# A change to a kernel

A Trainium2 kernel in raw Bass. Each change is traced through the code before it is run; then its result is given, and at the end why.

## The inputs

From the reference program:

~~~python
D_MODEL = 1024
BATCH = 1
SEQ = 1024
DEPTH = 1
CTX_LEN = 256
GRID_W = 64
GLA_HEADS = 4
GLA_DK = 128
GLA_DV = 256
GLA_KW = GLA_HEADS * GLA_DK
GLA_VW = GLA_HEADS * GLA_DV
GATE_RANK = 16
GATE_NORM = 16.0
CHUNK = 64
ROPE_BASE = 10000.0
POOL_WINDOWS = (2, 4, 8, 16)
POOL_GROUPS = 4
POOL_W = D_MODEL
POOL_GW = POOL_W // POOL_GROUPS
EPS = 1e-6
IN_SPLITS = (GLA_KW, GLA_KW, GLA_VW, GLA_VW, GATE_RANK, GATE_RANK, POOL_W, POOL_W, D_MODEL, D_MODEL)
D_IN = 2 * GLA_KW + 2 * GLA_VW + 2 * GATE_RANK + 2 * POOL_W + 2 * D_MODEL
HEAD_DIM = 64
N_HEADS = D_MODEL // HEAD_DIM
N_FOX_HEADS = N_HEADS // 2
N_SB_HEADS = N_HEADS - N_FOX_HEADS
FOX_WIDTH = N_FOX_HEADS * HEAD_DIM
SB_WIDTH = N_SB_HEADS * HEAD_DIM
MIX_WIDTH = FOX_WIDTH + SB_WIDTH
IN_COLS = 3 * FOX_WIDTH + N_FOX_HEADS + 3 * SB_WIDTH
D_FF = ((8 * D_MODEL // 3 + 127) // 128) * 128
CONV_WIDTH = 3
BLOCK_Q = 128
_drawn_inputs = setup_inputs
def setup_inputs(seed=0):
    out = dict(first_inputs(seed))
    for name, value in second_inputs(seed + 1).items():
        if name != "x":
            out[name + "_2"] = value
    return out
def setup_inputs(seed=0):
    import zlib
    import numpy as np
    out = dict(_drawn_inputs(seed))
    spreads = {}
    factors = {'b_mod': 3.776, 'conv_b_2': 5.013}
    for name, (base, spread) in spreads.items():
        noise = np.random.default_rng([zlib.crc32(name.encode()), seed]).standard_normal(out[name].shape)
        drawn = base * np.exp(spread * noise) if base else spread * noise
        out[name] = __import__('jax').numpy.asarray(drawn.astype(out[name].dtype))
    for name, factor in factors.items():
        out[name] = (out[name] * factor).astype(out[name].dtype)
    return out
~~~

## The kernel

This version passes the check below. Parts that the changes do not touch are left out, as marked.

~~~python
import numpy as np
import concourse.bass as bass
from concourse import mybir
F32 = mybir.dt.float32
F32R = mybir.dt.float32r
BF16 = mybir.dt.bfloat16
U8 = mybir.dt.uint8
U16 = mybir.dt.uint16
ALU = mybir.AluOpType
ACT = mybir.ActivationFunctionType
AX = mybir.AxisListType
P = 128
D = 1024
KT = D // P
T = 1024
TT = T // P
TC = 256
NB = 512
EPS = 1e-6
HEADS, DK, DV = 4, 128, 256
# ... lines 21 to 23 left out
CH = 128
# ... lines 25 to 33 left out
HD = 64
# ... lines 35 to 37 left out
DFF = 2816
FT = DFF // P
# ... lines 40 to 59 left out
GLA_JOBS = 10
# ... lines 61 to 67 left out
J_FFN = J_OUT2 + KT
# ... lines 69 to 71 left out
        self.known, self.at, self.n, self.loop, self.sems = known, {}, {}, {}, {}
# ... lines 73 to 76 left out
    def mark(self, engine, name, ins, turn=None):
        ins.then_inc(self.sems[engine], 1)
        self.n[engine] += 1
        key = (engine, name) if turn is None else (engine, name, turn)
        assert key not in self.at, key
        self.at[key] = (self.n[engine], self.loop.get(engine))
        return ins
    def value(self, engine, name, turn=None):
# ... lines 85 to 88 left out
        if (engine, name) not in table:
# ... lines 90 to 94 left out
        before, per = self.known.get(loop, (0, 1))
        return before + (n - before) + turn * per
    def wait(self, eng, engine, name, turn=None):
        if type(turn) is int and turn < 0:
            return
        eng.wait_ge(self.sems[engine], self.value(engine, name, turn))
    def wait_last(self, eng, engine, names, turn=None):
        self.wait(eng, engine, max(names, key=lambda name: self.value(engine, name, 0)), turn)
# ... lines 103 to 107 left out
        self.before = self.n[engine]
# ... lines 109 to 111 left out
        self.at[self.loop[engine]] = (self.before, per)
# ... lines 113 to 115 left out
def program(nc, a, out, known):
    base = (nc.sbuf_base + 511) // 512 * 512
    KB = 1024
    END = 229344 - base
    def sb(name, off, shape, dt=F32):
        return nc.alloc_sbuf_tensor_at(name, shape, dt, offset=base + off)[tuple(slice(None) for _ in shape)]
    H = [sb("H_hi", 0, [P, KT, T], F32R), sb("H_lo", 32 * KB, [P, KT, T], F32R)]
# ... lines 123 to 128 left out
    ident = sb("ident", C0 + 1152, [P, P])
# ... lines 130 to 138 left out
    W0 = C0 + 4608
# ... lines 140 to 144 left out
    G = [nc.alloc_psum_tensor(f"G{s}", [P, 2 * NB], F32)[:, :] for s in range(2)]
    S2 = nc.alloc_psum_tensor("S2", [P, 2 * NB], F32)[:, :]
    U2 = nc.alloc_psum_tensor("U2", [P, 2 * NB], F32)[:, :]
# ... lines 148 to 154 left out
    sem = nc.alloc_semaphore
    w_landed = [sem("w_landed0"), sem("w_landed1")]
    w_hi_made, w_ready, gemm_done = sem("w_hi_made"), sem("w_ready"), sem("gemm_done")
    S = Steps(known)
    S.start(nc, ("pe", "act", "dve", "pool"))
    engines = {"pe": nc.tensor, "act": nc.scalar, "dve": nc.vector, "pool": nc.gpsimd}
    def passes(slot, mov, tiles, dst, n_cols=T, late=None):
        return products((w_hi[:, slot], w_lo[:, slot]), mov, tiles, dst, n_cols, late)
    def products(weights, mov, tiles, dst, n_cols, late=None):
        (whi, wlo), (hi, lo) = weights, mov
# ... lines 165 to 188 left out
        dst, src = w_hi[:, slot, 0:kt, :], w_raw[:, slot, 0:kt, :]
# ... lines 190 to 201 left out
    def settle(eng, turn=None):
# ... lines 203 to 217 left out
        at = o = (o + step - 1) // step * step
# ... lines 219 to 237 left out
    rstd = take("x_rstd", [P, TT])
# ... lines 239 to 274 left out
    SLOTS = len(pre_w)
# ... lines 276 to 284 left out
        at = GLA_JOBS * (n - 1) if n < 5 else GLA_JOBS * ((n - 5) // 2) + 2 + (n - 5) % 2
# ... lines 286 to 296 left out
        hi, raw = pre_w[j % SLOTS][0][:, 0:kt, :], pre_raw[j % SLOTS][:, 0:kt, :]
# ... lines 298 to 309 left out
        (hi, lo), raw = (t[:, 0:kt, :] for t in pre_w[j % SLOTS]), pre_raw[j % SLOTS][:, 0:kt, :]
# ... lines 311 to 337 left out
    with nc.Block() as block:
# ... lines 339 to 662 left out
            def do(name, ins):
                S.mark("dve", name, ins)
                S.wait(v, "dve", name)
# ... lines 666 to 1171 left out
        def _(v):
            def me(name, h):
                S.wait(v, "dve", name, h)
# ... lines 1175 to 1257 left out
            for h in range(HEADS):
# ... lines 1259 to 1266 left out
                for d in range(2):
                    for i in range(4):
                        S.wait(v, "pe", f"updates {d}{i}", h)
                        for n in range(2):
# ... lines 1271 to 1273 left out
                            to = c + 1 if d == 0 else c - 1
# ... lines 1275 to 1305 left out
        X2 = take("x2", [P, KT, T])
        gs, bs = take("tiles_in", [P, 2, T]), take("tiles_made", [P, 2, T])
# ... lines 1308 to 1325 left out
        def low_parts(j0, first, pairs, kt=KT):
# ... lines 1327 to 1337 left out
        def low_part(eng, parts, k):
            return eng.tensor_tensor(parts[1][:, k, :], parts[1][:, k, :].bitcast(F32), parts[0][:, k, :].bitcast(F32), ALU.subtract)
# ... lines 1340 to 1431 left out
            def do(name, ins):
                S.mark("dve", name, ins)
                return name
            def me(name, turn=None):
                S.wait(v, "dve", name, turn)
# ... lines 1437 to 1472 left out
        TILES, STEPS, SHIFT = 2 * TT, 2 * TT * 2 * HEADS, 2
# ... lines 1474 to 1542 left out
        for half in range(2):
# ... lines 1544 to 1548 left out
        def over_features(dst, src):
            for n in range(2):
                mm = nc.tensor.matmul(dst[n], ones, src[:, n * NB:(n + 1) * NB], start=True, stop=True)
            return mm
        def halves_of(pair):
            return [pair[:, 0:NB], pair[:, NB:2 * NB]]
        def blocks_of(bank, w):
            return bank[:, 0:w * P].rearrange("p (b t) -> p b t", t=P)
        def own_rows(hh):
            return slice(HD * hh, HD * hh + HD)
        def other_rows(hh):
# ... lines 1560 to 1566 stand in the diff
            return par[:, R0["fn"] + k:R0["fn"] + k + 1]
        def read_of(k):
# ... lines 1569 to 1575 stand in the diff
        AREA = W0 + 64 * KB
        s0 = J_FFN % 2
# ... lines 1578 to 1584 left out
        summed = {"S1": sb("up_sum_1", hole(0, 6), [P, PAIRS_OF, P]), "S2": sb("up_sum_2", hole(1, 6), [P, PAIRS_OF, P])}
        summed |= {n: sb(f"up_sum_{n}", SLOT_AT[n][1], [P, PAIRS_OF, P]) for n in ("S3", "S4")}
        up_raw = [sb("up_raw0", 64 * KB, [P, 2, KT, P]), sb("up_raw1", AREA + 32 * KB, [P, 2, KT, P])]
        first_product = sb("first_product", AREA + 48 * KB, [P, NB])
        u2, u3 = sb("sum_u2", AREA, [P, NB]), sb("sum_u3", AREA + 2 * KB, [P, NB])
        un = sb("up_normed", AREA + 8 * KB, [P, 2, T])
# ... lines 1591 to 1596 stand in the diff
        def raw_loaded(eng, p):
            eng.wait_ge(raw_landed[p % 2], 32 * (p // 2) + 32)
        def slab_free(eng, p, name):
            if p:
                S.wait(eng, "pe", f"product {name}", p - 1)
            elif name in ("S2", "S1"):
                eng.wait_ge(gemm_done, J_FFN - 1)
            elif name in ("S3", "22"):
                eng.wait_ge(gemm_done, J_FFN)
        def slab_source(p, name):
            return summed[name] if name[0] == "S" else raw_part(p, name)
        def slab_high(eng, p, name):
            slab_free(eng, p, name)
            if name[0] == "S":
                S.wait(eng, "pool", f"made {name}", p)
            else:
                raw_loaded(eng, p)
            S.mark("act", f"high {name}", eng.activation(slot_hi[name], slab_source(p, name), ACT.Copy), p)
# ... lines 1615 to 1618 left out
        OUT_ORDER = (0, 2, 4, 6, 1, 3, 5, 7)
        EARLY_PAIRS = [(G[1], G[0], U2)[k % 3] for k in range(KT)]
        LATE_PAIRS = [(U2, G[1], G[0])[i % 3] for i in range(KT - 2)] + [G[1], U2]
# ... lines 1622 to 1636 left out
        def late_made(eng, i):
            if i % 2:
                eng.wait_ge(gemm_done, J_OUT2 + HEADS + i // 2 + 1)
            else:
                S.wait(eng, "pe", "out2 late", i)
# ... lines 1642 to 1698 left out
        def _(pe):
# ... lines 1700 to 1724 left out
            def piece(q, p):
                h, part = divmod(p, 3)
# ... lines 1727 to 1735 left out
                cols = slice(half * NB, half * NB + NB)
# ... lines 1737 to 1745 left out
            def scores(g):
# ... lines 1747 to 1759 left out
                for b in range((w + NB - 1) // NB):
                    cols = slice(b * NB, min(w, (b + 1) * NB))
# ... lines 1762 to 1774 left out
            def values(g):
                _, hh, tt = tile_of(g)
                r, at = g // TILES, g % 4 * HD
# ... lines 1778 to 1830 left out
            def parts(w_at, tiles, pair, lows=None):
# ... lines 1832 to 1877 left out
        def _(act):
# ... lines 1879 to 2005 left out
            S.wait(act, "pe", "sb spread")
# ... lines 2007 to 2010 left out
            S.wait(act, "pe", "fox spread")
# ... lines 2012 to 2014 left out
            for m in range(2, HEADS):
                parts_high(m)
# ... lines 2017 to 2057 stand in the diff
                S.mark("dve", name, ins, turn)
                return name
            def me(name, turn=None):
                S.wait(v, "dve", name, turn)
# ... lines 2062 to 2072 left out
            def diagonals(name, dst, rstd):
# ... lines 2074 to 2090 left out
            def evac(q, h):
# ... lines 2092 to 2104 left out
                cols = slice(half * NB, half * NB + NB)
# ... lines 2106 to 2133 left out
                    do("first", v.tensor_tensor_reduce(out=p, in0=(masked_sums if mask_in_sums(g) else fsum[hh])[:, 0:w], in1=Z[g % 2][:, 0:w], scale=1.0, scalar=1e30,
                                                       op0=ALU.add, op1=ALU.min, accum_out=mn[:, g % 2, :]), g)
# ... lines 2136 to 2140 left out
                    do("first", v.tensor_tensor_scan(left[:, T - w:T][:, ::-1], n_[:, 0:w][:, ::-1], n_[:, 0:w], 1.0, ALU.mult, ALU.bypass), g)
# ... lines 2142 to 2211 left out
            for k in range(KT):
# ... lines 2213 to 2215 left out
                if k == 0:
                    S.wait(v, "act", "sb spread")
# ... lines 2218 to 2225 left out
            do("out2 zero", v.memset(S2, 0.0))
            me("out2 zero")
# ... lines 2228 to 2271 stand in the diff
        LAST_F = FFN_GROUPS[LAST][1] - 1
        LAST_FT = FFN_GROUPS[LAST][0]
        ROWS = range(LAST_F + 1)
        AHEAD = 3
# ... lines 2276 to 2282 stand in the diff
        yr = [sb("y_rows0", W0 + 12 * KB, [P, D]), sb("y_rows1", W0 + 16 * KB, [P, D])]
        xr = [sb("x_rows0", W0 + 20 * KB, [P, D]), sb("x_rows1", W0 + 24 * KB, [P, D])]
        orow = [sb("out_rows0", W0 + 40 * KB, [P, D]), sb("out_rows1", W0 + 44 * KB, [P, D])]
        squared = sb("rows_squared", W0 + 48 * KB, [P, 2, NB])
        rows_landed, fin_landed = [sem(f"down_rows_landed{f}") for f in ROWS], sem("final_row_landed")
        tile_landed, x3_landed = [sem(f"act_landed{k}") for k in range(KT)], [sem(f"x3_landed{k}") for k in range(KT)]
# ... lines 2289 to 2295 left out
        row_raw = [sb(f"row_raw{f}", at[1], [P, D]) for f, at in enumerate(ROW_AT)]
        BANK = [G[1][:, 0:NB], G[1][:, NB:T], G[0][:, 0:NB], G[0][:, NB:T]]
# ... lines 2298 to 2304 stand in the diff
            if name in ("12", "S4"):
                return H[x][:, 2 * j + 1, tokens[0 if name == "12" else 1]]
# ... lines 2307 to 2309 left out
        def group_tile(jj):
            g, k = divmod(jj, KT)
            return (H, A)[g % 2], KT * g + k
# ... lines 2313 to 2315 left out
        def _(sp):
# ... lines 2317 to 2325 left out
            def store_act(p):
                S.wait(sp, "dve", "act made", p)
                sp.dma_start(act_d[p], made[:, p % 2, :]).then_inc(act_stored[p % 2], 16)
            def load_tile(t):
                (_, low), f = group_tile(t)
                act_in_memory(sp, f)
                sp.dma_start(low[:, t % KT, :].bitcast(F32), act_d[f]).then_inc(tile_landed[t % KT], 16)
# ... lines 2333 to 2346 left out
            S.wait(sp, "pe", "product 12", END_P)
            for t in range(6):
                load_tile(t)
            S.wait(sp, "pool", "low S1", END_P)
            load_tile(6)
            load_tile(7)
            store_act(END_P - 1)
            def load_x3(k):
# ... lines 2355 to 2373 stand in the diff
                        load_row(f)
                    for f in ROWS:
                        load_tile(2 * KT + f)
            sp.wait_ge(gemm_done, J_DOWN + DOWN_JOBS)
# ... lines 2378 to 2387 left out
        def _(g_):
            def made_sum(p, name, first, second, op):
                if name in ("S3", "S4"):
                    slab_free(g_, p, name)
                else:
                    S.wait(g_, "pool", f"low {name}", p - 1)
                S.mark("pool", f"made {name}", g_.tensor_tensor(summed[name], first, second, op), p)
# ... lines 2395 to 2419 stand in the diff
                low(p, "S4")
                low(p, "12")
# ... lines 2422 to 2443 stand in the diff
                    row_low(jj - KT - 2)
            row_low(4)
            row_low(5)
        @block.tensor
# ... lines 2448 to 2455 stand in the diff
                    for w, x in ((slot_hi, 0), (slot_hi, 1), (slot_lo, 0)):
# ... lines 2457 to 2492 stand in the diff
                product(p, "S2")
                S.wait(pe, "dve", "value sum", p - 1)
                product(p, "S1")
                S.wait(pe, "dve", "u2", p)
                product(p, "S3")
                S.wait(pe, "dve", "gate first", p)
                product(p, "22")
            def down(jj, freed):
                j = J_DOWN + jj
                parts, _ = group_tile(jj)
                pe.wait_ge(w_ready, j + 1)
                S.wait(pe, *freed)
                slot, dst = j % 2, G[(j + 1) % 2]
# ... lines 2506 to 2512 stand in the diff
                                           start=k == 0 and w is w_hi and m is parts[0], stop=k == KT - 1 and w is w_lo)
                mm.then_inc(gemm_done, 1)
# ... lines 2515 to 2545 left out
            for t in range(AHEAD + 1, TT):
# ... lines 2547 to 2551 left out
                else:
                    rows(t, ROWS[:3], [0])
                    turned(t)
                    rows(t, ROWS[3:], [0])
# ... lines 2556 to 2563 stand in the diff
                S.mark("act", "first product", act.activation(first_product, bank_of(p, 0), ACT.Copy), p)
            def tap(p, m):
                S.wait(act, "dve", ("gate half", "value half")[m], p)
                S.wait(act, "dve", "act made", p - 1)
                if m == 0:
                    S.wait(act, "act", "silu", p - 1)
                elif p == 0:
                    S.wait(act, "act", "rstd copied")
                k = p + m * FT
                S.mark("act", f"tap {m}", act.activation(y[m], un[:, m, :], ACT.Identity, bias=conv_col(0, k), scale=conv_col(3, k)), p)
            def silu(p):
                S.wait(act, "dve", "conv 0", p)
                S.wait(act, "dve", "act made", p - 1)
                S.mark("act", "silu", act.activation(silu_g, y[0], ACT.Silu), p)
            def tile_high(t):
                parts, _ = group_tile(t)
                act.wait_ge(tile_landed[t % KT], 16 * (t // KT) + 16)
                S.mark("act", "tile hi", act.activation(parts[0][:, t % KT, :], parts[1][:, t % KT, :].bitcast(F32), ACT.Copy), t)
            def down_high(jj):
                j = J_DOWN + jj
                split_hi(act, j, j % 2, j // 2 + 1)
# ... lines 2585 to 2634 stand in the diff
                    tile_high(KT + jj - 2)
# ... lines 2636 to 2647 left out
            for t in range(TT):
# ... lines 2649 to 2658 left out
                S.wait(act, "dve", f"rstd {t}")
                S.mark("act", f"staged {t}", act.activation(orow[t % 2][:, halves[0]], orow[t % 2][:, halves[0]], ACT.Identity, scale=rN[:, t:t + 1]))
        @block.vector
        def _(v):
            def do(name, ins, turn=None):
                S.mark("dve", name, ins, turn)
# ... lines 2665 to 2713 stand in the diff
                me("u3", p)
                S.wait(v, "act", "tap 1", p - 1)
                do("value first", v.tensor_tensor(un[:, 1, tokens[1]], u3, bank_of(p, 3), ALU.subtract), p)
            def value_first(p):
                S.wait(v, "pe", "product 22", p)
                do("value sum", v.tensor_tensor(un[:, 1, tokens[0]], u3, bank_of(p, 0), ALU.add), p)
                me("value sum", p)
                me("value first", p)
                do("value half", v.tensor_tensor(un[:, 1, :], un[:, 1, :], rt, ALU.mult), p)
            def conv(p, m):
                S.wait(v, "act", f"tap {m}", p)
                k, x, dst = p + m * FT, un[:, m, :], y[m]
                do(f"near {m}", v.scalar_tensor_tensor(dst[:, 1:T], x[:, 0:T - 1], conv_col(2, k), dst[:, 1:T], ALU.mult, ALU.add), p)
                me(f"near {m}", p)
                do(f"conv {m}", v.scalar_tensor_tensor(dst[:, 2:T], x[:, 0:T - 2], conv_col(1, k), dst[:, 2:T], ALU.mult, ALU.add), p)
            def product_made(p):
                S.wait(v, "act", "silu", p)
                me("conv 1", p)
# ... lines 2732 to 2753 stand in the diff
                value_first(p)
            gate_first(END_P)
            conv(END_P - 1, 1)
# ... lines 2757 to 2771 stand in the diff
                if jj < KT:
                    v.wait_ge(x3_landed[k], 16)
                v.wait_ge(gemm_done, J_DOWN + jj + 1)
# ... lines 2775 to 2800 left out
def slabs(w, cols, r0=0, kt=KT):
# ... lines 2802 to 2838 left out
    half = np.array([1, 2, 4, 8])[:, None]
# ... lines 2840 to 2862 left out
    _, steps = write_down({})
    nc, _ = write_down(steps)
    return run(nc, [arrays], core_ids=[0]).results[0]["out"]
~~~

## The check

Each version is built for the chip and then run in the instruction-level simulator with its race detector on. The run must end, and the outputs must be finite and agree with the reference within bounds. A version can fail by a data race, a semaphore race, a deadlock, NaN or inf, wrong values, a read of memory that it has not written, or a refusal by the build. The simulator fills memory that was never written with NaN and refuses most reads of bytes that still belong to an earlier tile.

## Change 1, to the kernel above

~~~diff
--- before.py
+++ after.py
@@ -1560,7 +1560,7 @@
             return own_rows(1 - hh)
         tokens = (slice(0, NB), slice(NB, T))
         x3_d, act_d = scratch("x3_d", (KT, P, T)), scratch("act_d", (FT, P, T))
-        x3_stored, raw_landed = [sem("x3_stored0"), sem("x3_stored1")], [sem("up_landed0"), sem("up_landed1")]
+        x3_stored, raw_landed = [sem(f"x3_stored{k}") for k in range(KT)], [sem("up_landed0"), sem("up_landed1")]
         act_stored = [sem("act_stored0"), sem("act_stored1")]
         PAIRS_OF = KT // 2
         def ffn_gain(k):
@@ -1569,7 +1569,7 @@
             return tokens[0] if k % 2 == 0 else slice(0, T)
         T_raw = sb("sums_raw", W0 + 32 * KB, [P, 4, PAIRS_OF, NB])
         T_hi, T_lo = sb("sums_hi", W0, [P, 4, PAIRS_OF, NB], F32R), sb("sums_lo", W0 + 32 * KB, [P, 4, PAIRS_OF, NB], F32R)
-        x_last = sb("x_last_scaled", W0 + 8 * KB, [P, 2, NB])
+        TERM_AT = (3, 2, 0, 1)
         def hole(x, k):
             return (32 * x + 4 * k + 2) * KB
         SPAN = 2 * KB
@@ -1591,6 +1591,11 @@
         silu_g = sb("silu_gate", AREA + 16 * KB, [P, T])
         made = sb("made", AREA + 24 * KB, [P, 2, T])
         UP_ORDER = ("11", "S4", "12", "S2", "S1", "S3", "22")
+        def sums_high(i, js):
+            S.mark("act", f"sums' high part {i} {js.start}", nc.scalar.activation(T_hi[:, TERM_AT[i], js], T_raw[:, TERM_AT[i], js], ACT.Copy))
+        def sums_low(i, js):
+            S.wait(nc.vector, "act", f"sums' high part {i} {js.start}")
+            S.mark("dve", f"sums' low part {i} {js.start}", nc.vector.tensor_tensor(T_lo[:, TERM_AT[i], js], T_raw[:, TERM_AT[i], js], T_hi[:, TERM_AT[i], js].bitcast(F32), ALU.subtract))
         def raw_part(p, name):
             m, half = int(name[0]) - 1, int(name[1]) - 1
             return up_raw[p % 2][:, m, :, :].rearrange("p (j e) c -> p j e c", e=2)[:, :, half, :]
@@ -2017,41 +2022,48 @@
                 for k in (2 * m - 4, 2 * m - 3):
                     S.wait(act, "dve", "fox normed", k)
                     S.mark("act", "fox hi", act.activation(A[0][:, k, :], fox[:, k, :], ACT.Copy), k)
-            def scaled_high(k):
-                act.wait_ge(x3_stored[k % 2], 16 * (k // 2) + 16)
+            def high(k, cols, name, turn=None):
+                S.mark("act", name, act.activation(H[0][:, k, cols], X2[:, k, cols], ACT.Identity, scale=ffn_gain(k)), turn)
+            def scaled(k):
+                act.wait_ge(x3_stored[k], 16)
+                S.wait(act, "dve", "out2 lo", k)
                 S.mark("act", "x3 scaled", act.activation(X2[:, k, :], X2[:, k, :], ACT.Identity, scale=ffn_gain(k)), k)
-                S.wait(act, "act", "x3 scaled", k)
-                S.mark("act", "out2 hi", act.activation(H[0][:, k, read_of(k)], X2[:, k, read_of(k)], ACT.Copy), k)
             parts_high(HEADS)
             parts_high(HEADS + 1)
             for i, k in enumerate(OUT_ORDER):
                 if i in (2, 4):
                     parts_high(HEADS + i // 2 + 1)
+                if i == 7:
+                    for name in ("S1", "S2"):
+                        slab_high(act, 0, name)
+                    S.wait(act, "dve", "sums 0", 3)
+                    sums_high(0, slice(3, 4))
+                    S.wait(act, "dve", "sums 1", 2)
+                    sums_high(1, slice(0, 3))
+                    S.wait(act, "dve", "out2 last 1")
+                    high(k, tokens[1], "out2 last hi 1")
+                    S.wait(act, "dve", "sums 1", 3)
+                    sums_high(1, slice(3, 4))
+                    S.wait(act, "dve", "out2 last 0")
+                    high(k, tokens[0], "out2 last hi 0")
+                else:
+                    S.wait(act, "dve", "out2 job", k)
+                act.dma_start(x3_d[k], X2[:, k, :]).then_inc(x3_stored[k], 16)
+                if i == 7:
+                    S.wait(act, "pe", "product 11", 0)
+                    S.mark("act", "first product", act.activation(first_product, G[1][:, 0:NB], ACT.Copy), 0)
+                if i:
+                    S.wait(act, "dve", "out2 sum", OUT_ORDER[i - 1])
+                S.mark("act", "out2 square", act.activation(bs[:, 1, :], X2[:, k, :], ACT.Square), k)
+                if i < 7:
+                    high(k, read_of(k), "out2 hi", k)
+                if 2 <= i < 6:
+                    scaled(OUT_ORDER[i - 2])
                 if i == 6:
                     for name in ("11", "S4", "12"):
                         slab_high(act, 0, name)
-                    S.wait(act, "dve", "sums 1 to 0")
-                    S.mark("act", "sums' high part 1", act.activation(T_hi[:, 2, 0:1], T_raw[:, 2, 0:1], ACT.Copy), 0)
-                if i == 7:
-                    for name in ("S1", "S2"):
-                        slab_high(act, 0, name)
-                if i:
-                    scaled_high(OUT_ORDER[i - 1])
-                if i == 5:
-                    S.wait(act, "dve", "sums 0 of", KT // 2 - 1)
-                    S.mark("act", "sums' high part 0", act.activation(T_hi[:, 3], T_raw[:, 3], ACT.Copy))
-                if i < KT - 1:
-                    S.wait(act, "dve", "out2 job", k)
-                else:
-                    for n in (1, 0):
-                        S.wait(act, "dve", f"out2 last {n}")
-                        S.mark("act", f"out2 last hi {n}", act.activation(H[0][:, k, tokens[n]], X2[:, k, tokens[n]], ACT.Identity, scale=ffn_gain(k)))
-                    for n in (1, 0):
-                        S.mark("act", f"x3 last scaled {n}", act.activation(x_last[:, n, :], X2[:, k, tokens[n]], ACT.Identity, scale=ffn_gain(k)))
-                act.dma_start(x3_d[k], X2[:, k, :]).then_inc(x3_stored[k % 2], 16)
-                if i:
-                    S.wait(act, "dve", "out2 sum", OUT_ORDER[i - 1])
-                S.mark("act", "out2 square", act.activation(bs[:, 1, :], X2[:, k, :], ACT.Square), k)
+                    S.wait(act, "dve", "sums 0", 2)
+                    sums_high(0, slice(0, 3))
         @block.vector
         def _(v):
             def do(name, ins, turn=None):
@@ -2228,44 +2240,42 @@
             def first_sums(j):
                 S.wait(v, "act", "x3 scaled", 2 * j)
                 x = X2[:, 2 * j, :]
-                if j >= 2:
-                    do("sums 1 begun", v.tensor_tensor(T_raw[:, 2, j, :], x[:, tokens[0]], x[:, tokens[1]], ALU.subtract), j)
-                do("sums 0 of", v.tensor_tensor(T_raw[:, 3, j, :], x[:, tokens[0]], x[:, tokens[1]], ALU.subtract), j)
+                do("sums 0", v.tensor_tensor(T_raw[:, TERM_AT[0], j, :], x[:, tokens[0]], x[:, tokens[1]], ALU.subtract), j)
             def second_sums(j):
-                S.wait(v, "act", "x3 scaled", 2 * j + 1)
-                me("sums 0 of", j)
-                do(f"sums 1 to {j}", v.tensor_tensor(T_raw[:, 2, j, :], X2[:, 2 * j + 1, tokens[1]], T_raw[:, 3, j, :], ALU.add))
-            def out2_low(k):
-                S.wait(v, "act", "out2 hi", k)
-                do("out2 lo", v.tensor_tensor(H[1][:, k, read_of(k)], X2[:, k, read_of(k)], H[0][:, k, read_of(k)].bitcast(F32), ALU.subtract), k)
-            for i, k in enumerate(OUT_ORDER):
-                if i:
-                    out2_low(OUT_ORDER[i - 1])
+                k = 2 * j + 1
+                me("sums 0", j)
+                do("sums 1", v.scalar_tensor_tensor(T_raw[:, TERM_AT[1], j, :], X2[:, k, tokens[1]], ffn_gain(k), T_raw[:, TERM_AT[0], j, :], ALU.mult, ALU.add), j)
+            def out2_low(k, cols, name, turn=None):
+                S.wait(v, "act", name.replace("lo", "hi"), turn)
+                do(name, v.scalar_tensor_tensor(H[1][:, k, cols], X2[:, k, cols], ffn_gain(k), H[0][:, k, cols].bitcast(F32), ALU.mult, ALU.subtract), turn)
+            def last_half(n):
+                k = OUT_ORDER[-1]
+                do(f"out2 last {n}", v.tensor_tensor(X2[:, k, tokens[n]], X2[:, k, tokens[n]], LATE_PAIRS[-1][:, tokens[n]], ALU.add))
+                me(f"out2 last {n}")
+            for i, k in enumerate(OUT_ORDER[:-1]):
                 me("out2 with sb", k)
                 late_made(v, i)
-                if i < KT - 1:
-                    do("out2 job", v.tensor_tensor(X2[:, k, :], X2[:, k, :], LATE_PAIRS[i], ALU.add), k)
-                else:
-                    for n in (1, 0):
-                        do(f"out2 last {n}", v.tensor_tensor(X2[:, k, tokens[n]], X2[:, k, tokens[n]], LATE_PAIRS[i][:, tokens[n]], ALU.add))
-                    for n in (1, 0):
-                        S.wait(v, "act", f"out2 last hi {n}")
-                        do(f"out2 last lo {n}", v.scalar_tensor_tensor(H[1][:, k, tokens[n]], X2[:, k, tokens[n]], ffn_gain(k), H[0][:, k, tokens[n]].bitcast(F32), ALU.mult, ALU.subtract))
-                    S.wait(v, "act", "x3 scaled", OUT_ORDER[i - 1])
-                    me("sums 1 begun", 2)
-                    do("sums 1 to 2", v.tensor_tensor(T_raw[:, 2, 2, :], T_raw[:, 2, 2, :], X2[:, 5, tokens[1]], ALU.add))
+                do("out2 job", v.tensor_tensor(X2[:, k, :], X2[:, k, :], LATE_PAIRS[i], ALU.add), k)
+                if i >= 3:
+                    first_sums(i - 3)
+                if i >= 5:
+                    second_sums(i - 5)
                 S.wait(v, "act", "out2 square", k)
                 if i:
                     me("out2 sum", OUT_ORDER[i - 1])
-                do("out2 sum", v.tensor_tensor(bs[:, 0, :] if i == KT - 1 else S2, S2, bs[:, 1, :], ALU.add), k)
-                if 1 <= i <= 4:
-                    first_sums(i - 1)
-                if i in (5, 6):
-                    second_sums(i - 5)
-                if i == 6:
-                    S.wait(v, "act", "sums' high part 0")
-                    me("sums 1 to 1")
-                    do("sums' low part 0", v.tensor_tensor(T_lo[:, 3], T_raw[:, 3], T_hi[:, 3].bitcast(F32), ALU.subtract))
+                do("out2 sum", v.tensor_tensor(S2, S2, bs[:, 1, :], ALU.add), k)
+                out2_low(k, read_of(k), "out2 lo", k)
+            second_sums(2)
+            me("sums 1", 2)
+            sums_low(0, slice(0, 3))
+            late_made(v, KT - 1)
+            last_half(1)
+            second_sums(3)
+            me("sums 1", 3)
+            sums_low(0, slice(3, 4))
+            last_half(0)
+            for n in (1, 0):
+                out2_low(OUT_ORDER[-1], tokens[n], f"out2 last lo {n}")
         w_up, w_down = a["w_up_2"], [a[f"w_down_2_{g}"] for g in range(len(FFN_GROUPS))]
         rN = gains
         LAST = len(FFN_GROUPS) - 1
@@ -2276,7 +2286,6 @@
         END_P = FT - 1
         J_DOWN = J_FFN
         DOWN_JOBS = LAST * KT
-        POOLED_TILES = (4,)
         rt = bs[:, 1, :]
         y = [U2, S2]
         fin_row = sb("final_row", W0 + 8 * KB, [P, D])
@@ -2298,7 +2307,7 @@
         def bank_of(p, i):
             return BANK[((0, 1, 2, 3), (2, 1, 3, 0), (3, 1, 0, 2))[p % 3][i]]
         BANK_AT = {"11": 0, "S4": 2, "12": 0, "S2": 1, "S1": 3, "S3": 1, "22": 0}
-        SUM_AT = {"S1": 3, "S2": 2, "S3": 0, "22": 1}
+        SUM_AT = {"S1": TERM_AT[0], "S2": TERM_AT[1], "S3": TERM_AT[2], "22": TERM_AT[3]}
         def up_moving(name, x, j):
             if name == "11":
                 return H[x][:, 2 * j, tokens[0]]
@@ -2355,19 +2364,21 @@
                 if k >= KT - 2:
                     act_in_memory(sp, END_P - KT + 1 + k)
                 sp.dma_start(X2[:, k, :], x3_d[k]).then_inc(x3_landed[k], 16)
-            store_act(END_P)
             load_down(2)
+            S.wait(sp, "dve", "gate half", END_P)
             load_x3(0)
             load_x3(1)
             load_down(3)
             S.wait(sp, "pe", "product 22", END_P)
+            load_tile(KT)
+            store_act(END_P)
             for k in range(2, KT):
-                load_tile(KT + k - 2)
                 load_x3(k)
+                load_tile(KT + k - 1)
             for jj in range(4, DOWN_JOBS):
                 load_down(jj)
-                if jj < 6:
-                    load_tile(KT + jj + 2)
+                if jj == 4:
+                    load_tile(2 * KT - 1)
                 elif jj == KT + 2:
                     sp.wait_ge(gemm_done, J_DOWN + KT)
                     for f in range(4):
@@ -2395,25 +2406,19 @@
             def low(p, name):
                 S.wait(g_, "act", f"high {name}", p)
                 S.mark("pool", f"low {name}", g_.tensor_tensor(slot_lo[name], slab_source(p, name), slot_hi[name].bitcast(F32), ALU.subtract), p)
-            def tile_low(t):
-                parts, _ = group_tile(t)
-                S.wait(g_, "act", "tile hi", t)
-                S.mark("pool", "tile lo", low_part(g_, parts, t % KT), t)
             def row_low(f):
                 S.wait(g_, "act", f"row hi {f}")
                 S.mark("pool", f"row lo {f}", g_.tensor_tensor(row_lo[f], row_raw[f], row_hi[f].bitcast(F32), ALU.subtract))
             def down_low(jj):
                 split_lo(J_DOWN + jj, (J_DOWN + jj) % 2)
-            def third_sums(js, first):
-                S.mark("pool", f"sums 2 {js.start}", g_.tensor_tensor(T_raw[:, 0, js], first, X2[:, 2 * js.start:2 * js.stop - 1:2, tokens[1]], ALU.subtract))
-            def third_low(js):
-                S.wait(g_, "act", f"sums' high part 2 {js.start}")
-                S.mark("pool", f"sums' low part 2 {js.start}", g_.tensor_tensor(T_lo[:, 0, js], T_raw[:, 0, js], T_hi[:, 0, js].bitcast(F32), ALU.subtract))
-            for p in range(FT):
+            def first_made(p):
                 raw_loaded(g_, p)
                 made_sum(p, "S1", raw_part(p, "21"), raw_part(p, "22"), ALU.add)
                 S.wait(g_, "pool", "made S1", p)
                 made_sum(p, "S2", summed["S1"], raw_part(p, "11"), ALU.subtract)
+            for p in range(FT):
+                if p != 1:
+                    first_made(p)
                 low(p, "11")
                 S.wait(g_, "pool", "made S2", p)
                 made_sum(p, "S4", raw_part(p, "12"), summed["S2"], ALU.subtract)
@@ -2422,22 +2427,12 @@
                 low(p, "S2")
                 low(p, "S1")
                 if p == 0:
-                    g_.wait_ge(gemm_done, J_FFN)
-                    S.wait(g_, "act", "x3 scaled", KT - 3)
-                    third_sums(slice(0, 3), X2[:, 1:KT - 1:2, tokens[1]])
-                    S.wait(g_, "act", "x3 last scaled 1")
-                    third_sums(slice(3, 4), x_last[:, 1:2, :])
+                    first_made(1)
                 made_sum(p, "S3", raw_part(p, "11"), raw_part(p, "21"), ALU.subtract)
-                if p == 0:
-                    third_low(slice(0, 3))
                 low(p, "S3")
-                if p == 0:
-                    third_low(slice(3, 4))
                 low(p, "22")
             S.wait(g_, "pe", "product S1", END_P)
             down_low(0)
-            for t in POOLED_TILES:
-                tile_low(t)
             for jj in range(1, DOWN_JOBS):
                 down_low(jj)
                 if KT + 2 <= jj < KT + 6:
@@ -2448,8 +2443,8 @@
         def _(pe):
             def product(p, name, last_sums=None):
                 S.wait(pe, "pool", f"low {name}", p)
-                dst = bank_of(p, BANK_AT[name])
-                first = name not in ("12", "S3")
+                dst = U2[:, tokens[0]] if (p, name) == (0, "S3") else bank_of(p, BANK_AT[name])
+                first = name not in ("12", "S3") or (p, name) == (0, "S3")
                 for j in range(PAIRS_OF):
                     if last_sums and j == PAIRS_OF - 1:
                         S.wait(pe, *last_sums)
@@ -2457,36 +2452,34 @@
                         mm = pe.matmul(dst, w[name][:, j, :], up_moving(name, x, j), start=first and j == 0 and w is slot_hi and x == 0,
                                        stop=j == PAIRS_OF - 1 and w is slot_lo, skip_group_check=not first)
                 S.mark("pe", f"product {name}", mm, p)
+            def sums_ready(i):
+                S.wait(pe, "dve", f"sums' low part {i} 0")
+                return "dve", f"sums' low part {i} 3"
             S.wait(pe, "dve", "out2 lo", KT - 2)
             S.wait(pe, "dve", "out2 job", 5)
             product(0, "11")
-            S.wait(pe, "dve", "sums' low part 0")
-            product(0, "S1")
+            product(0, "S1", sums_ready(0))
             S.wait(pe, "dve", "out2 last lo 1")
             product(0, "S4")
+            S.wait(pe, "dve", "out2 last lo 0")
+            S.wait(pe, "act", "first product", 0)
+            product(0, "12")
+            product(0, "S2", sums_ready(1))
+            product(0, "S3", sums_ready(2))
+            S.wait(pe, "act", "gate copied")
+            product(0, "22", sums_ready(3))
             S.wait(pe, "dve", "out2 sum", KT - 1)
             for t in range(TT):
                 mm = pe.matmul(S2[:, t:t + 1], bs[:, 0, t * P:(t + 1) * P], ones[:, 0:1], start=True, stop=True)
             S.mark("pe", "out2 summed", mm)
-            S.wait(pe, "dve", "out2 last lo 0")
-            S.wait(pe, "act", "first product", 0)
-            product(0, "12")
-            S.wait(pe, "dve", "sums' low part 1 1")
-            product(0, "S2", ("dve", "sums' low part 1 3"))
-            S.wait(pe, "act", "out2 root")
-            S.wait(pe, "dve", "out2 diagonals")
-            S.mark("pe", "out2 spread", over_features(halves_of(S2), bs[:, 0, :]))
-            S.wait(pe, "pool", "sums' low part 2 0")
-            S.wait(pe, "dve", "u2", 0)
-            product(0, "S3", ("pool", "sums' low part 2 3"))
-            S.wait(pe, "dve", "sums' low part 3")
-            S.wait(pe, "dve", "gate first", 0)
-            product(0, "22")
             for p in range(1, FT):
                 S.wait(pe, "dve", "third", p - 1)
                 product(p, "11")
                 S.wait(pe, "dve", "value first", p - 1)
                 product(p, "S4")
+                if p == 1:
+                    S.wait(pe, "dve", "out2 diagonals")
+                    S.mark("pe", "out2 spread", over_features(halves_of(S2), bs[:, 0, :]))
                 S.wait(pe, "act", "first product", p)
                 product(p, "12")
                 S.wait(pe, "dve", "u3", p - 1)
@@ -2506,7 +2499,7 @@
                 for k in range(KT):
                     if jj % KT == 0:
                         t = jj + k
-                        S.wait(pe, "pool" if t in POOLED_TILES else "dve", "tile lo", t)
+                        S.wait(pe, "dve", "tile lo", t)
                     for w, m in ((w_hi, parts[0]), (w_hi, parts[1]), (w_lo, parts[0])):
                         for n in range(2):
                             mm = pe.matmul(dst[:, halves[n]], w[:, slot, k, :], m[:, k, halves[n]],
@@ -2556,8 +2549,6 @@
                     rows(t, ROWS, [1])
         @block.scalar
         def _(act):
-            def sums_high(name, at, js):
-                S.mark("act", f"sums' high part {name} {js.start}", act.activation(T_hi[:, at, js], T_raw[:, at, js], ACT.Copy))
             def first_copied(p):
                 S.wait(act, "pe", "product 11", p)
                 S.wait(act, "dve", "u3", p - 1)
@@ -2585,50 +2576,55 @@
             def row_high(f):
                 act.wait_ge(rows_landed[f], 16)
                 S.mark("act", f"row hi {f}", act.activation(row_hi[f], row_raw[f], ACT.Copy))
-            S.wait(act, "dve", "sums 1 to 2")
-            sums_high(1, 2, slice(1, 3))
-            first_copied(0)
-            S.wait(act, "pool", "sums 2 0")
-            sums_high(2, 0, slice(0, 3))
+            def slabs_high(p, names):
+                for name in names:
+                    slab_high(act, p, name)
+            slabs_high(0, UP_ORDER[5:])
+            for j in range(PAIRS_OF):
+                S.wait(act, "dve", "sums 3", j)
+            for js in (slice(0, 3), slice(3, 4)):
+                sums_high(3, js)
+            S.wait(act, "pe", "product 12", 0)
+            S.mark("act", "gate copied", act.activation(un[:, 0, tokens[0]], bank_of(0, 0), ACT.Copy))
+            S.wait(act, "dve", "sums 2", 2)
+            sums_high(2, slice(0, 3))
+            S.wait(act, "dve", "sums 2", 3)
+            sums_high(2, slice(3, 4))
+            slabs_high(1, UP_ORDER)
             S.wait(act, "pe", "out2 summed")
             S.mark("act", "out2 root", act.activation(rN, S2[:, 0:TT], ACT.Sqrt, scale=1.0 / D, bias=epsc))
-            S.wait(act, "dve", "sums 1 to 3")
-            sums_high(1, 2, slice(3, 4))
-            S.wait(act, "pool", "sums 2 3")
-            sums_high(2, 0, slice(3, 4))
-            slab_high(act, 0, "S3")
-            slab_high(act, 0, "22")
-            S.wait(act, "dve", "sums 3 3")
-            S.mark("act", "sums' high part 3", act.activation(T_hi[:, 1], T_raw[:, 1], ACT.Copy))
+            first_copied(1)
             S.wait(act, "pe", "out2 spread")
             S.mark("act", "rstd copied", act.activation(rt, S2, ACT.Copy))
-            for p in range(FT):
-                if p:
-                    first_copied(p)
-                    tap(p - 1, 1)
-                more = p < END_P
-                if more:
-                    for name in UP_ORDER[:5]:
-                        slab_high(act, p + 1, name)
-                else:
-                    for t in range(2):
-                        tile_high(t)
-                    S.wait(act, "pe", "product S2", END_P)
-                    down_high(0)
+            tap(0, 0)
+            tap(0, 1)
+            slabs_high(2, UP_ORDER[:5])
+            silu(0)
+            tap(1, 0)
+            slabs_high(2, UP_ORDER[5:])
+            silu(1)
+            for p in range(2, END_P):
+                first_copied(p)
+                tap(p - 1, 1)
+                slabs_high(p + 1, UP_ORDER[:5])
                 tap(p, 0)
-                if more:
-                    for name in UP_ORDER[5:]:
-                        slab_high(act, p + 1, name)
-                else:
-                    for t in range(2, 5):
-                        tile_high(t)
+                slabs_high(p + 1, UP_ORDER[5:])
                 silu(p)
-            tap(END_P, 1)
-            tile_high(5)
+            first_copied(END_P)
+            tap(END_P - 1, 1)
+            for t in range(2):
+                tile_high(t)
+            S.wait(act, "pe", "product S2", END_P)
+            down_high(0)
+            for t in range(2, 6):
+                tile_high(t)
             S.wait(act, "pe", "product 22", END_P)
             down_high(1)
             for t in range(6, KT):
                 tile_high(t)
+            tap(END_P, 0)
+            silu(END_P)
+            tap(END_P, 1)
             for jj in range(2, DOWN_JOBS):
                 down_high(jj)
                 if jj < KT + 2:
@@ -2665,49 +2661,70 @@
                 return name
             def me(name, turn=None):
                 S.wait(v, "dve", name, turn)
-            def part_low(name, at, js):
-                S.wait(v, "act", f"sums' high part {name} {js.start}")
-                do(f"sums' low part {name} {js.start}", v.tensor_tensor(T_lo[:, at, js], T_raw[:, at, js], T_hi[:, at, js].bitcast(F32), ALU.subtract))
-            def fourth_sums(js, first):
-                do(f"sums 3 {js.start}", v.tensor_tensor(T_raw[:, 1, js], first, T_raw[:, 2, js], ALU.subtract))
-            me("sums 1 to 2")
-            fourth_sums(slice(0, 3), X2[:, 1:KT - 1:2, tokens[0]])
-            me("sums 3 0")
-            S.wait(v, "act", "sums' high part 1", 0)
-            do("sums' low part 1", v.tensor_tensor(T_lo[:, 2, 0:1], T_raw[:, 2, 0:1], T_hi[:, 2, 0:1].bitcast(F32), ALU.subtract), 0)
-            part_low(1, 2, slice(1, 3))
-            S.wait(v, "act", "x3 last scaled 0")
-            me("sums 1 begun", 3)
-            do("sums 1 to 3", v.tensor_tensor(T_raw[:, 2, 3:4], T_raw[:, 2, 3:4], x_last[:, 1:2, :], ALU.add))
-            me("sums 1 to 3")
-            fourth_sums(slice(3, 4), x_last[:, 0:1, :])
-            me("sums 3 3")
-            part_low(1, 2, slice(3, 4))
-            S.wait(v, "act", "out2 root")
-            do("out2 rstd", v.reciprocal(rN, rN))
-            me("out2 rstd")
-            do("out2 diagonals", v.tensor_tensor(bs[:, 0, :].rearrange("p (t c) -> p t c", c=P), ident.unsqueeze(1).to_broadcast([P, TT, P]),
-                                                 rN.unsqueeze(2).to_broadcast([P, TT, P]), ALU.mult))
-            S.wait(v, "act", "sums' high part 3")
-            do("sums' low part 3", v.tensor_tensor(T_lo[:, 1], T_raw[:, 1], T_hi[:, 1].bitcast(F32), ALU.subtract))
+            def third_sums(j):
+                k = 2 * j + 1
+                do("sums 2", v.scalar_tensor_tensor(T_raw[:, TERM_AT[2], j, :], X2[:, k, tokens[1]], ffn_gain(k), X2[:, k - 1, tokens[1]], ALU.mult, ALU.subtract), j)
+            def fourth_sums(j):
+                k = 2 * j + 1
+                do("sums 3", v.scalar_tensor_tensor(T_raw[:, TERM_AT[3], j, :], X2[:, k, tokens[0]], ffn_gain(k), T_raw[:, TERM_AT[1], j, :], ALU.mult, ALU.subtract), j)
+            parts_of = (slice(0, 3), slice(3, 4))
+            for j in range(PAIRS_OF):
+                fourth_sums(j)
+            me("sums 3", PAIRS_OF - 1)
+            for js in parts_of:
+                sums_low(1, js)
+            for j in range(PAIRS_OF):
+                third_sums(j)
+            me("sums 2", PAIRS_OF - 1)
+            for i in (2, 3):
+                for js in parts_of:
+                    sums_low(i, js)
+            S.wait(v, "act", "out2 square", KT - 1)
+            me("out2 sum", KT - 3)
+            do("out2 sum", v.tensor_tensor(bs[:, 0, :], S2, bs[:, 1, :], ALU.add), KT - 1)
+            def first_pair():
+                S.wait(v, "pe", "product S3", 0)
+                do("u2", v.tensor_tensor(u2, first_product, bank_of(0, 1), ALU.add), 0)
+                me("u2", 0)
+                do("u3", v.tensor_tensor(u3, u2, U2[:, tokens[0]], ALU.add), 0)
+                do("u4", v.tensor_tensor(u2, u2, bank_of(0, 3), ALU.subtract), 0)
+                me("u4", 0)
+                do("third", v.tensor_tensor(un[:, 0, tokens[1]], u2, bank_of(0, 2), ALU.add), 0)
+                me("u3", 0)
+                do("value first", v.tensor_tensor(un[:, 1, tokens[1]], u3, bank_of(0, 3), ALU.subtract), 0)
+                S.wait(v, "act", "out2 root")
+                do("out2 rstd", v.reciprocal(rN, rN))
+                me("out2 rstd")
+                do("out2 diagonals", v.tensor_tensor(bs[:, 0, :].rearrange("p (t c) -> p t c", c=P), ident.unsqueeze(1).to_broadcast([P, TT, P]),
+                                                     rN.unsqueeze(2).to_broadcast([P, TT, P]), ALU.mult))
+                S.wait(v, "pe", "product 22", 0)
+                do("value sum", v.tensor_tensor(un[:, 1, tokens[0]], u3, bank_of(0, 0), ALU.add), 0)
+                S.wait(v, "act", "rstd copied")
+                me("third", 0)
+                do("gate half", v.tensor_tensor(un[:, 0, :], un[:, 0, :], rt, ALU.mult), 0)
+                me("value sum", 0)
+                me("value first", 0)
+                do("value half", v.tensor_tensor(un[:, 1, :], un[:, 1, :], rt, ALU.mult), 0)
             def gate_first(p):
                 S.wait(v, "pe", "product 12", p)
                 S.wait(v, "act", "tap 0", p - 1)
-                if p == 0:
-                    S.wait(v, "act", "rstd copied")
                 do("gate first", v.tensor_tensor(un[:, 0, tokens[0]], bank_of(p, 0), rt[:, tokens[0]], ALU.mult), p)
             def second_sum(p):
                 S.wait(v, "pe", "product S2", p)
                 S.wait(v, "act", "first product", p)
                 do("u2", v.tensor_tensor(u2, first_product, bank_of(p, 1), ALU.add), p)
-            def gate_second(p):
+            def third(p):
                 S.wait(v, "pe", "product S1", p)
                 me("u2", p)
                 do("u4", v.tensor_tensor(u2, u2, bank_of(p, 3), ALU.subtract), p)
                 me("u4", p)
                 do("third", v.tensor_tensor(u2, u2, bank_of(p, 2), ALU.add), p)
+            def gate_half(p):
                 me("third", p)
                 do("gate half", v.tensor_tensor(un[:, 0, tokens[1]], u2, rt[:, tokens[1]], ALU.mult), p)
+            def gate_second(p):
+                third(p)
+                gate_half(p)
             def value_second(p):
                 S.wait(v, "pe", "product S3", p)
                 do("u3", v.tensor_tensor(u3, first_product, bank_of(p, 1), ALU.add), p)
@@ -2732,22 +2749,28 @@
                 if p >= 2:
                     act_in_memory(v, p - 2)
                 elif p == 1:
-                    v.wait_ge(x3_stored[1], 64)
+                    v.wait_ge(x3_stored[KT - 1], 16)
                 do("act made", v.tensor_tensor(made[:, p % 2, :], silu_g, y[1], ALU.mult), p)
             def tile_low(t):
                 parts, _ = group_tile(t)
                 S.wait(v, "act", "tile hi", t)
                 do("tile lo", low_part(v, parts, t % KT), t)
-            for p in range(END_P):
-                if p == 0:
-                    S.wait(v, "pool", "sums 2 3")
-                    second_sum(p)
-                    gate_first(p)
-                else:
-                    gate_first(p)
-                    conv(p - 1, 1)
-                    second_sum(p)
-                    product_made(p - 1)
+            first_pair()
+            me("gate half", 0)
+            conv(0, 0)
+            gate_first(1)
+            second_sum(1)
+            gate_second(1)
+            value_second(1)
+            conv(0, 1)
+            value_first(1)
+            product_made(0)
+            conv(1, 0)
+            for p in range(2, END_P):
+                gate_first(p)
+                conv(p - 1, 1)
+                second_sum(p)
+                product_made(p - 1)
                 gate_second(p)
                 value_second(p)
                 conv(p, 0)
@@ -2757,15 +2780,15 @@
             second_sum(END_P)
             product_made(END_P - 1)
             tile_low(0)
-            gate_second(END_P)
+            third(END_P)
+            tile_low(1)
             value_second(END_P)
-            for t in (1, 2, 3):
+            for t in range(2, KT):
                 tile_low(t)
+            gate_half(END_P)
+            value_first(END_P)
             conv(END_P, 0)
-            value_first(END_P)
             conv(END_P, 1)
-            for t in range(5, KT):
-                tile_low(t)
             product_made(END_P)
             for jj in range(DOWN_JOBS):
                 k = jj % KT
~~~

### Trace

1. The diff in order.
 - `x3_stored` becomes one semaphore per k.
 - `x_last` goes and `TERM_AT = (3, 2, 0, 1)` arrives.
 - `sums_high`/`sums_low` are shared helpers on ACT and DVE.
 - The ACT out2 loop writes H[0] through `high`, scales only even X2 tiles in place, and copies "first product" 0 at i=7.
 - The DVE out2 loop applies the gain in `scalar_tensor_tensor`.
 - `SUM_AT` takes its values from `TERM_AT`.
 - SP reorders the tail loads.
 - Pool drops the third sums and runs `first_made(1)` early.
 - PE puts product S3 of p=0 in U2 and moves the sum and spread matmuls.
 - ACT unrolls p=0 and p=1.
 - DVE gains `first_pair` and a hand-ordered p=1.
 - The DVE tail is reordered.

2. Sums. With OUT_ORDER (0,2,4,6,1,3,5,7), `scaled(OUT_ORDER[i - 2])` for i=2..5 scales k=0,2,4,6, each after `S.wait(act, "dve", "out2 lo", k)`. Does DVE read an unscaled even tile? `first_sums(i - 3)` waits "x3 scaled" 2j: i=3 needs k=0, scaled at ACT i=2; i=6 needs k=6, scaled at i=5. Odd tiles stay raw, and "sums 1", "sums 2" and "sums 3" multiply them by `ffn_gain(k)`. The algebra matches the former scaled copies.

3. T_raw and T_lo share W0+32 KB. Does `sums_low` destroy a term still needed? `sums_low(0, slice(0, 3))` follows `me("sums 1", 2)`; the j=3 piece follows `me("sums 1", 3)`. Term 1 is lowered after `me("sums 3", PAIRS_OF - 1)`. Indices 0 and 1 are first written after `late_made(v, KT - 1)`, which waits for gemm_done J_OUT2+4+3+1 = J_FFN. No term is lost.

4. PSUM for p=0. Products 11 and 12 use bank 0, with "first product" copied between them. S2 uses bank 1, S4 bank 2, S1 bank 3 and S3 U2's first half. U2 was last read by "out2 last 0", and PE waits for "out2 last lo 0", issued later on DVE with "out2 last 0" already waited for. Product 22 reuses bank 0 after "gate copied". For p=1, bank_of gives 2,1,3,0: product 11 waits "third" 0, S4 waits "value first" 0, S1 waits "value sum" 0. Those readers are finished.

5. Can the start lock up? ACT runs all of `slabs_high(1, UP_ORDER)` before "out2 root". Those slabs need the p=0 products and Pool's sums. Pool made S1 and S2 of p=1 before S3 of p=0, and they need only raw 1 and low S1/S2 of 0. Product 22 of 0 needs low part 3, whose high part ACT has already issued. "out2 summed" follows product 22 and the DVE sum. "out2 spread" at p=1 waits for "out2 diagonals", which DVE issues before `S.wait(v, "pe", "product 22", 0)`. No cycle appears in the printed lines.

6. The x3 store waits. Formerly `scaled_high` waited for every k but 7, and `v.wait_ge(x3_stored[1], 64)` covered all odd tiles. Now `scaled` covers 0,2,4,6 and DVE waits for `x3_stored[KT - 1]` only. Who waits for 1, 3 and 5? No printed line does. `load_x3(1)` later reads x3_d[1] and writes X2[:, 1, :] on the SP queue. Stores 1, 3, 5 and 7 share ACT's queue, but the Trainium skill's DMA page says completion is not FIFO per issuing engine: a later DMA's full count does not prove an earlier one landed. This is an unproved order, open to a race report. Microseconds of FFN work separate the two ends, so the data itself would ordinarily be in place.

7. The DVE prologue, written out for channel 1 of `un`. `first_pair` writes un[:,1,512:1024] ("value first" 0) and un[:,1,0:512] ("value sum" 0), then multiplies all of it by rt ("value half" 0). ACT `tap(0, 1)` reads that and makes y[1]. `conv(0, 1)` has still to add the two earlier taps: `x = un[:, m, :]`, reading `x[:, 0:T - 1]` and `x[:, 0:T - 2]`.

8. DVE's next calls are `conv(0, 0)`, `gate_first(1)`, `second_sum(1)`, `gate_second(1)`, `value_second(1)`, `conv(0, 1)`. Does value_second(1) touch the rows that conv(0,1) will read? Its last line is `do("value first", v.tensor_tensor(un[:, 1, tokens[1]], u3, bank_of(p, 3), ALU.subtract), p)`. It waits for `S.wait(v, "act", "tap 1", p - 1)`, which protects ACT's read, but conv(0,1) is later on the same DVE queue. So un[:,1,512:1024] already holds p=1's unnormalized value when conv(0,1) reads it.

9. Compare the steady loop at p=2 and at p=20: `gate_first(p)`, `conv(p - 1, 1)`, ..., `value_second(p)`. There conv of p-1 precedes the overwrite. At the end, `conv(END_P - 1, 1)` precedes `value_second(END_P)`. Only the p=1 prologue inverts the pair. Channel 0 is sound: `conv(0, 0)` precedes `gate_first(1)`.

10. Size of the damage. For feature tile 0 (128 of 2816 value channels), "near 1" output columns 513..1023 and "conv 1" columns 514..1023 take both neighbour taps from another channel tile, without rt. `product_made(0)` multiplies this y[1] by silu, and it is stored as act_d[0], which all eight down products of the first group consume. Everything stays finite. About a twenty-second of the hidden width is wrong for half the tokens, and it reaches every output feature there.

11. Tail. `gate_half(END_P)` follows the tile lows; `load_x3(0)` waits on it. `tile_high(6..7)` follows product 22, whose own wait on DVE is "gate first". These orders close without a cycle.

12. The overwrite in step 8 is fixed by DVE program order and occurs on every schedule; the unwaited stores of step 6 are possible rather than certain. The forecast is finite but wrong outputs, with a race report over x3_d as the rival.

Verdict before the run: it gives wrong values (chance of passing: 5 in 100).

### Result

The version failed with a data race.

~~~text
RaceCondition: Single-core race (core 0)
WRITE(up_normed_8742) without proper synchronization with prior op READ(x2_7152) that updates x3_stored3 to 16, but this WRITE only waited on x3_stored3 >= 0. The prior op is SDMA packets on HWDGE queue of Activation (qActDynamicHW) engines 0,1,2,3,4,5,6,7,8,9,10,11,12,13,14,15 (#126 on engine 0).
Prior Instruction I-14817 : ACT DMACopy wait:S[dve_steps]>=884 out=[dt.float32@x3_d_set+393216:[[1024, 128], [1, 1024]]] in=[dt.float32@x2_7152_set+3072:[[8192, 128], [1, 1024]]] queue=qActDynamicHW mode=Copy oob_is_err=True cce_op=AluOpType.bypass single_packet=False ant_dge_precooked=True  update:S[x3_stored3]+=16
Current Instruction I-21256 : DVE TensorTensor wait:S[dve_steps]>=918 out=[dt.float32@up_normed_8742_set+1536:[[2048, 128], [1, 512]]] in=[dt.float32@sum_u3_8741_set:[[512, 128], [1, 512]], dt.float32@G0_set+512:[[1024, 128], [1, 512]]] op=AluOpType.subtract  update:S[dve_steps]++1
~~~

## Trying a fix

Step 6 saw that nobody waits for stores 1, 3 and 5, but missed where that bites first. The message pairs the ACT store reading `X2[:, 3, :]` (offset 3072) with a DVE write to `un[:, 1, tokens[1]]` (offset 1536) from `G[0][:, NB:T]`: "value first" 0 in `first_pair`, in bytes shared with X2. Dropping the odd tiles' waits from `scaled_high` exposed it. DVE needs store 3 before that write; `load_x3` needs each store before reloading, which also mends 1 and 5.
The same sharing puts u3 (`AREA + 2 * KB`) in X2 tile 0: `load_x3(0)` waits only for "gate half" END_P, while the later "value sum" still reads u3, so that wait moves. Step 8's inverted `conv(0, 1)` is mended too.

~~~diff
--- before.py
+++ after.py
@@ -2364,7 +2364,8 @@
                 if k >= KT - 2:
                     act_in_memory(sp, END_P - KT + 1 + k)
+                sp.wait_ge(x3_stored[k], 16)
                 sp.dma_start(X2[:, k, :], x3_d[k]).then_inc(x3_landed[k], 16)
             load_down(2)
-            S.wait(sp, "dve", "gate half", END_P)
+            S.wait(sp, "dve", "value sum", END_P)
             load_x3(0)
             load_x3(1)
@@ -2692,4 +2693,5 @@
                 do("third", v.tensor_tensor(un[:, 0, tokens[1]], u2, bank_of(0, 2), ALU.add), 0)
                 me("u3", 0)
+                v.wait_ge(x3_stored[3], 16)
                 do("value first", v.tensor_tensor(un[:, 1, tokens[1]], u3, bank_of(0, 3), ALU.subtract), 0)
                 S.wait(v, "act", "out2 root")
@@ -2762,6 +2764,6 @@
             second_sum(1)
             gate_second(1)
+            conv(0, 1)
             value_second(1)
-            conv(0, 1)
             value_first(1)
             product_made(0)
~~~

The full count of `x3_stored[3]` puts the store's read before both writes of `un[:, 1]`, and each reload now follows its own store. Waiting for "value sum" covers the last read of u2 and u3. `conv(0, 1)` needs only "tap 1" 0, which ACT issues without needing `value_second(1)`, so no cycle arises. Each store semaphore is raised once, by 16. The main risk is another early load in the reordered tail, whose addresses are partly left out. Chance of passing: 77 in 100.

The patched version failed with a data race.

~~~text
RaceCondition: Single-core race (core 0)
WRITE(up_normed_8742) without proper synchronization with prior op READ(up_normed_8742) which is DVE instruction #1079, but this WRITE is only synchronized with DVE instructions through #1078.
Prior Instruction I-21282 : DVE TensorScalarPtr wait:S[dve_steps]>=927 out=[dt.float32@U2_set+2:[[1024, 128], [1, 1022]]] in=[dt.float32@up_normed_8742_set:[[2048, 128], [1, 1022]], dt.float32@par_56_set+150:[[282, 128], [1, 1]], dt.float32@U2_set+2:[[1024, 128], [1, 1022]]] op0=AluOpType.mult reverse0=False op1=AluOpType.add reverse1=False apply_transpose=False is_tensor_scalar_addr=False is_scalar_tensor_tensor=True is_tensor_tensor_scan=False negate_second_output=False  update:S[dve_steps]++1
[cut]
~~~

### A second try, on top of the first

The run shows the first fault gone: "value first" 0 passed, and another race that it hid now appears. The prior read waits `dve_steps` >= 927. Counting from "u3" 0 at 918, 927 is "near 0" of `conv(0, 0)`, so the read is "conv 0" 0 on `un[:, 0, 0:1022]`. The message is cut before the write, but the next call, `gate_first(1)`, writes `un[:, 0, tokens[0]]` after waiting only for "product 12" and "tap 0", so its ordering ends at "near 0". Queue order on DVE does not cover that read. From p=3 on, `value_first` stands between and waits for later DVE steps. `conv(1, 0)` before `gate_first(2)` has the same gap, so the wait belongs inside `gate_first`.

~~~diff
--- before.py
+++ after.py
@@ -2711,4 +2711,5 @@
                 S.wait(v, "pe", "product 12", p)
                 S.wait(v, "act", "tap 0", p - 1)
+                me("conv 0", p - 1)
                 do("gate first", v.tensor_tensor(un[:, 0, tokens[0]], bank_of(p, 0), rt[:, tokens[0]], ALU.mult), p)
             def second_sum(p):
~~~

Every `gate_first(p)` now follows the completion of "conv 0" p - 1, which DVE has always issued earlier, so the wait cannot lock up. "gate half" 1 writes the other half of the channel later and is covered too. For channel 1, "value first" 1 waits for "u3" 1, issued after `conv(0, 1)`. The remaining DVE overwrites of p=1 and the tail follow a later wait. What stays open is the reordered tail loads, whose addresses are partly left out. Chance of passing: 77 in 100.

The patched version passed the check.

The pass confirms both waits that the messages asked for, though not on a chip; the swap of `conv(0, 1)` and the u3 wait were not tested alone. Some order is surplus: `gate_first` needs the new wait only at p=1, and on a chip store 7 already covers each reload in `load_x3`. "`conv(1, 0)` before `gate_first(2)` has the same gap" is false: "silu" 1 waits for "conv 0" 1, and `first_copied(2)` and "product 12" 2 follow. The u3 overlap rests partly on X2's left-out base.

## Why change 1 failed

The rule for the store comes from the message and the Trainium skill's DMA page: a DMA's own semaphore proves it finished only at the full count, and until then the DMA may still read its source. Before the change `scaled_high` gave that proof for stores 1, 3 and 5.

A chip has no ordering here either, though much work lies between store and overwrite, so damage there is possible but not shown (not run).

The second rule comes from the second message: the check accepts a DVE write over bytes that an earlier DVE instruction reads at another extent only when a wait or an explicit drain covers that read. Before the change `value_first(0)` stood between `conv(0, 0)` and `gate_first(1)`, with waits on later DVE steps. For this pair the wait answers the check: both instructions are on DVE's in-order queue, and no run shows that a chip would overwrite the bytes before they are read.

The trace in hindsight. Step 6 found that stores 1, 3 and 5 had lost their waits, but looked for the next user only at `load_x3(1)`. A store also holds its source tile, which a buffer laid over X2 can overwrite earlier. `v.wait_ge(x3_stored[KT - 1], 16)` before `made`, at `AREA + 24 * KB`, hinted that AREA overlays X2: tile 7 at `made[:, 1, :]` puts tile 3 at `un[:, 1, :]`. Step 12 then ranked by timing, while the checker reports a missing order whatever the gap.

Step 9 called channel 0 sound because `conv(0, 0)` precedes `gate_first(1)`; the second run showed that this order on one queue was not enough for the check. On channel 1, steps 7 to 10 look sound, and the patched version moves `conv(0, 1)` ahead of `value_second(1)`. Wrong values from the old order were not run.

Step 11 closed too early. "gate half" of END_P precedes "value sum" of END_P, which reads `u3`, likely in X2 tile 0, the target of `load_x3(0)`; the patched version waits for "value sum".

Step 6 also read the DMA page too broadly. A later DMA on ACT's queue that runs on fewer engines proves nothing of the earlier one's other engines, while these stores have one shape, and the message puts store 3 on all 16 engines. The page says an engine's semaphore increment lands only after that engine's earlier writes. So on a chip the full count of store 7, which DVE awaits before `made`, covers stores 1, 3 and 5 before `load_x3`, but it comes too late for "value first" of p=0. The check, within one queue of one DMA engine, orders a later packet's write after an earlier packet's read but not after an earlier write. `load_x3` issues its loads on SP's queue, not on the stores' queue, so that rule does not decide them.

To carry over. When a change splits a shared DMA semaphore or drops waits on it, list for every store who next writes its SBUF source, overlaid buffers included, and who reads its destination, and find the wait that precedes that access. When it reorders DVE's steps, do the same for each read that a DVE overwrite at another extent follows.
